# A change to a kernel

A Trainium2 kernel in raw Bass. Each change is traced through the code before it is run; then its result is given, and at the end why.

## The inputs

From the reference program:

~~~python
D_MODEL = 1024
BATCH = 1
SEQ = 256
DEPTH = 1
DEC_BATCH = 8
DEC_SEQ = 1
PAST_LEN = 1024
PAGE_SIZE = 128
N_HEADS = 16
N_KV_HEADS = 2
HEAD_DIM = 64
GROUP = N_HEADS // N_KV_HEADS
WINDOW = 128
ATTN_W = N_HEADS * HEAD_DIM
KV_W = N_KV_HEADS * HEAD_DIM
D_RNN = 1280
N_RNN_BLOCKS = 10
RNN_BLOCK = D_RNN // N_RNN_BLOCKS
CONV_W = 4
LRU_C = 8.0
N_EXPERTS = 32
TOP_K = 4
D_FF = 1024
SWIGLU_LIMIT = 7.0
SWIGLU_ALPHA = 1.702
MOE_BLOCK = 128
LN_EPS = 1e-5
DEEPNORM_ALPHA = (2 * DEPTH) ** 0.25
DEEPNORM_BETA = (8 * DEPTH) ** -0.25
PROJ_SPLITS = [ATTN_W, KV_W, KV_W, D_RNN, D_RNN, D_MODEL, D_MODEL]
PROJ_W = sum(PROJ_SPLITS)
kernel_name = "hybrid_swa_rglru_moe_deepnorm_step"
~~~

The reference program's inputs, by name, type and shape:

~~~text
x_prompt: float32 [1, 256, 1024]
x_sample: float32 [8, 1, 1024]
cache_k: float32 [1, 8, 128, 2, 64]
cache_v: float32 [1, 8, 128, 2, 64]
state_conv: float32 [1, 8, 3, 1280]
state_h: float32 [1, 8, 1280]
w_in: float32 [1, 1024, 5888]
attn_sinks: float32 [1, 16]
conv_w: float32 [1, 4, 1280]
conv_b: float32 [1, 1280]
rg_wa: float32 [1, 10, 128, 128]
rg_ba: float32 [1, 1280]
rg_wx: float32 [1, 10, 128, 128]
rg_bx: float32 [1, 1280]
rg_lambda: float32 [1, 1280]
w_attn_out: float32 [1, 1024, 1024]
w_rnn_out: float32 [1, 1280, 1024]
w_out: float32 [1, 1024, 1024]
ln1_g: float32 [1, 1024]
ln1_b: float32 [1, 1024]
w_router: float32 [1, 1024, 32]
b_router: float32 [1, 32]
w_up: float32 [1, 32, 1024, 2048]
b_up: float32 [1, 32, 2048]
w_down: float32 [1, 32, 1024, 1024]
b_down: float32 [1, 32, 1024]
ln2_g: float32 [1, 1024]
ln2_b: float32 [1, 1024]
~~~

## The kernel

This version passes the check below. Parts that the changes do not touch are left out, as marked.

~~~python
from contextlib import ExitStack
import numpy as np
import concourse.bass as bass
from concourse import mybir
F32 = mybir.dt.float32
F32R = mybir.dt.float32r
I32 = mybir.dt.int32
ALU = mybir.AluOpType
ACT = mybir.ActivationFunctionType
AX = mybir.AxisListType
P = 128
D = 1024
SEQ, DECB = 256, 8
T = SEQ + DECB
KD = D // P
TILES = [(0, 128), (128, 128), (256, 8)]
# ... lines 17 to 23 left out
NE, TOPK, DFF = 32, 4, 1024
FT = 2 * DFF // P
# ... lines 26 to 32 left out
MAXOVER = 16
NB = NE + MAXOVER
NCOL = NB + 2
BIG = 4096.0
INVALID = 1e30
RING = 6
SLOT = 2048
SPLITS = 4
UPC = 8
NG = 4
# ... lines 43 to 47 left out
C_OV = C_SLOPE + 1
C_EIDX = C_OV + MAXOVER
C_W = C_EIDX + 1
# ... lines 51 to 94 left out
    for n, (name, idx, _, _) in enumerate(tiles):
# ... lines 96 to 108 left out
def build(nc, a):
    chunks, tiles, order, NPC = plan()
    NCH = len(chunks)
    CH_AO, CH_RO, CH_OUT, CH_LN, CH_BUP = NPC, NPC + 4, NPC + 12, NPC + 16, NPC + 17
    NT1 = len(tiles)
    N_GATES = max(n for n in range(NT1) if tiles[n][0] == "i") + 1
    def flat(name):
        ap = a[name]
        return ap[0]
    with ExitStack() as whole:
        def sb(name, shape, dt=F32, scope=whole):
            return scope.enter_context(nc.sbuf_tensor(name, shape, dt))
        def sem(name):
            return whole.enter_context(nc.semaphore(name))
        bank = [whole.enter_context(nc.psum_tensor(f"bank{i}", [P, 512], F32)) for i in range(8)]
        const = sb("const", [P, C_W])
        ident = const[:, C_ID:C_ID + P]
        stack = const[:, C_STACK:C_STACK + CAP]
# ... lines 127 to 133 stand in the diff
        bup = sb("bup", [P, FT, NB])
        tablei = sb("tablei", [1, NB + 2], I32)
        ones = sb("ones", [P, P])
        stats = sb("stats", [P, 3, 12])
        mv = sb("mv", [P, 3, 2])
        sd = sb("sd", [P, 3])
        rstd = sb("rstd", [P, 3])
        warm = sb("warm", [P, 1])
        epsc = sb("epsc", [P, 1])
        early = ExitStack()
        xT = sb("xT", [P, KD, T], scope=early)
# ... lines 145 to 192 left out
        rt = rgf[:, 0:768].rearrange("p (i t e) -> p i t e", i=8, t=3)
        lgt = rgf[:, 768:864].rearrange("p (t e) -> p t e", t=3)
        m8 = rgf[:, 864:888].rearrange("p (t e) -> p t e", t=3)
        rsm = rgf[:, 888:900].rearrange("p (i t) -> p i t", i=4)
        posmT = rgf[0:NE, 900:900 + T]
        ov = rgf[0:NE, 1164:1172]
        selm = rgf[0:NE, 1172:1172 + NB]
# ... lines 200 to 204 left out
        hi = sb("hi", [P, SPLITS, SLOT], F32R, scope=late)
        lo = sb("lo", [P, SPLITS, SLOT], F32R, scope=late)
# ... lines 207 to 209 left out
        xh = sb("xh", [P, 3, D], F32R, scope=late)
        xl = sb("xl", [P, 3, D], F32R, scope=late)
# ... lines 212 to 219 left out
        yT = sb("yT", [P, KD, T], scope=late)
# ... lines 221 to 230 left out
        loaded = [sem(f"loaded{i}") for i in range(RING)]
# ... lines 232 to 289 left out
        top_ready = sem("top_ready")
        exp_ready = sem("exp_ready")
        mask_ready = sem("mask_ready")
        count_done = sem("count_done")
        over_ready = sem("over_ready")
        start_done = sem("start_done")
        route_ready = sem("route_ready")
        route_turned = sem("route_turned")
        routeT_ready = sem("routeT_ready")
        table_done = sem("table_done")
        table_ready = sem("table_ready")
        v = sem("v")
        vm = sem("vm")
        onehot_ready = sem("onehot_ready")
        gated_ready = sem("gated_ready")
        gathered = sem("gathered")
        gx_ready = sem("gx_ready")
        gx_turned = sem("gx_turned")
        gated_turned = sem("gated_turned")
        gt_ready = sem("gt_ready")
        xh_ready = sem("xh_ready")
        xl_ready = sem("xl_ready")
        xg_ready = sem("xg_ready")
        split_free = sem("split_free")
        hi_ready = sem("hi_ready")
        lo_ready = sem("lo_ready")
# ... lines 316 to 323 left out
        y_ready = sem("y_ready")
        combined = sem("combined")
        added = sem("added")
        y_cleared = sem("y_cleared")
# ... lines 328 to 334 stand in the diff
        def loads(c):
            return sum(2 if chunks[x][0] == "ln1" else 1 for x in range(c % RING, min(c + 1, NCH), RING)) \
                + sum(2 if (x - NCH) % 12 < UPC else 1 for x in range(NCH, c + 1) if x % RING == c % RING)
        def chunk_ready(e, c):
            e.wait_ge(loaded[c % RING], 16 * loads(c))
        def low_ready(e, i, b):
            if i in ON_POOL:
                e.wait_ge(lo_pool_ready, b * len(ON_POOL) + (ON_POOL.index(i) + 1))
            else:
                e.wait_ge(lo_ready, b * len(ON_DVE) + (ON_DVE.index(i) + 1))
# ... lines 345 to 347 left out
        LOADED0 = [16 * loads(NCH + i) for i in range(12)]
        PER_BLOCK = [16 * (loads(NCH + i + 12) - loads(NCH + i)) for i in range(12)]
        block = whole.enter_context(nc.Block())
        @block.sync
        def _(sp):
            win = flat("w_in").rearrange("(k p) n -> p k n", p=P)
            wao = flat("w_attn_out").rearrange("(k p) n -> p k n", p=P)
            wro = flat("w_rnn_out").rearrange("(k p) n -> p k n", p=P)
            wout = flat("w_out").rearrange("(k p) n -> p k n", p=P)
            w_up = a["w_up"].rearrange("l e d (h j n) -> (l e d) h j n", h=2, j=NG)
            w_down = a["w_down"].rearrange("l e d n -> (l e d) n")
            def used(c):
                if c < NPC:
                    sp.wait_ge(tile_done, max(n for n in range(NT1) if tiles[n][2] == c) + 1)
                elif c < CH_RO:
                    sp.wait_ge(out_done, 2 * (c - CH_AO) + 2)
                elif c < CH_OUT:
                    sp.wait_ge(out_done, 8 + c - CH_RO + 1)
                elif c < CH_LN:
                    sp.wait_ge(mix_done, 3)
# ... lines 368 to 374 stand in the diff
            sp.dma_start(xtok[0:DECB, 2, :], a["x_sample"][:, 0, :]).then_inc(s_x, 16)
            for c, (kind, at0) in enumerate(chunks):
                if c >= RING:
                    used(c - RING)
                if kind == "win":
                    pieces = [(slot(c).rearrange("p (k n) -> p k n", k=KD), win[:, :, at0:at0 + 256])]
                elif kind in ("wa", "wx"):
                    pieces = [(slot(c)[:, 0:DR].rearrange("p (n d) -> p n d", n=RT),
                               flat("rg_" + kind).rearrange("n c d -> c n d"))]
                elif kind == "wao":
                    pieces = [(slot(c).rearrange("p (k n) -> p k n", k=KD), wao[:, :, at0:at0 + 256])]
                elif kind == "wro":
                    pieces = [(slot(c)[:, 0:DR].rearrange("p (k n) -> p k n", k=RT), wro[:, :, at0:at0 + P])]
                elif kind == "wout":
                    pieces = [(slot(c).rearrange("p (k n) -> p k n", k=2), wout[:, at0:at0 + 2, :])]
                elif kind == "ln1":
                    pieces = [(slot(c)[:, 0:D], a["ln1_g"].partition_broadcast(P)),
                              (slot(c)[:, D:2 * D], a["ln1_b"].partition_broadcast(P))]
                else:
                    pieces = [(slot(c)[0:NE, :], flat("b_up"))]
                for dst, src in pieces:
                    sp.dma_start(dst, src).then_inc(loaded[c % RING], 16)
            def moe_chunk(i, row0):
                c = NCH + i
                if i < UPC:
                    j, half = i // 2, i % 2
                    for h in range(2):
                        src = w_up[bass.ds(row0 + half * 512, 512), h, j, :].rearrange("(k p) n -> p k n", p=P)
                        dst = slot(c).rearrange("p (k h n) -> p k h n", k=4, h=2)[:, :, h, :]
                        sp.dma_start(dst, src).then_inc(loaded[c % RING], 16)
                    return
                src = w_down[bass.ds(row0 + (i - UPC) * 256, 256), :].rearrange("(k p) n -> p k n", p=P)
                dst = slot(c).rearrange("p (k n) -> p k n", k=2)
                sp.dma_start(dst, src).then_inc(loaded[c % RING], 16)
            for i in range(12):
                if i < RING:
                    used(NCH + i - RING)
                else:
                    low_ready(sp, i - RING, 0)
                moe_chunk(i, 0)
            sp.wait_ge(table_ready, 1)
            blocks = sp.value_load(tablei[0:1, NB:NB + 1], min_val=NE, max_val=NB)
            with sp.Fori(1, blocks) as b:
                e = sp.value_load(tablei[0:1, bass.ds(b, 1)], min_val=0, max_val=NE - 1)
                row0 = e * D
                before = b - 1
                for i in range(12):
                    if i < RING:
                        low_ready(sp, 12 + i - RING, before)
# ... lines 424 to 433 stand in the diff
                sp.dma_start(dst, xtok[0:n, t, :]).then_inc(y_out, 16)
            sp.wait_ge(y_out, 48)
        @block.gpsimd
        def _(pool):
# ... lines 438 to 456 left out
            blocks = pool.value_load(tablei[0:1, NB:NB + 1], min_val=NE, max_val=NB)
            with pool.Fori(0, blocks) as b:
                for i in ON_POOL:
                    pool.wait_ge(hi_ready, b * 12 + (i + 1))
                    pool.tensor_tensor(lo[:, i % SPLITS, :], slot(NCH + i), hi[:, i % SPLITS, :].bitcast(F32),
                                       ALU.subtract).then_inc(lo_pool_ready, 1)
        @block.scalar
        def _(act):
# ... lines 465 to 473 left out
            act.dma_start(sink[:, :], a["attn_sinks"].partition_broadcast(P)).then_inc(s_misc, 16)
# ... lines 475 to 479 left out
            act.dma_start(wr[:, :, :], flat("w_router").rearrange("(k p) e -> p k e", p=P)).then_inc(s_bd, 16)
            act.dma_start(brb[:, :], a["b_router"].partition_broadcast(P)).then_inc(s_bd, 16)
            def turned_x(g, frm, ready, done):
                act.wait_ge(ready, g + 1)
                if g < 4:
                    t, d0 = g // 2, 4 * (g % 2)
                    act.activation(xT[:, d0:d0 + 4, t * P:(t + 1) * P],
                                   bank[frm][:, :].rearrange("p (d n) -> p d n", d=4), ACT.Copy).then_inc(done, 1)
                else:
                    act.activation(xT[:, :, SEQ:T], bank[frm][:, 0:64].rearrange("p (d n) -> p d n", d=KD),
                                   ACT.Copy).then_inc(done, 1)
            for g in range(5):
                turned_x(g, g, x_turned, xT_ready)
            def exps(h):
                act.wait_ge(max_ready, h + 1)
                for blk in range(2):
                    last = act.activation(lg[:, h % 2, blk, :], lg[:, h % 2, blk, :], ACT.Exp,
                                          bias=negm[:, blk, h:h + 1], accum_out=rsum[:, blk, h:h + 1])
                last.then_inc(probs_ready, 1)
            for what, n in order:
                if what == "tile":
                    name, idx, _, _ = tiles[n]
# ... lines 502 to 510 left out
                    elif name in ("r", "i"):
# ... lines 512 to 514 left out
                        ins = act.activation((rg if name == "r" else ig)[:, idx, :], ps, ACT.Identity,
                                             bias=par[:, col:col + 1])
# ... lines 517 to 519 left out
                elif what == "kvturn":
                    act.wait_ge(lam_in, 1)
                    act.activation(lamt[:, 2, :], lamt[:, 1, :], ACT.Exp, scale=-1.0).then_inc(lam_exp, 1)
# ... lines 523 to 525 left out
                    act.activation(ktok[:, :], bank[6][:, 256:384], ACT.Copy).then_inc(kv_ready, 1)
                    act.activation(kv8[:, :, :], bank[7][0:DECB, 0:256].rearrange("p (b n) -> p b n", b=2), ACT.Copy)\
                        .then_inc(kv_ready, 1)
                elif what == "step":
                    h = n - 1
                    if 0 <= h < NH:
# ... lines 532 to 534 left out
                        act.activation(pT[:, h % 2, :], bank[6][:, 0:384], ACT.Copy).then_inc(pT_ready, 1)
                    h = n - 2
                    if 0 <= h < NH:
                        act.wait_ge(pv_done, h + 1)
                        act.activation(otok[:, :, h * HD:(h + 1) * HD],
                                       bank[7][:, (h % 4) * P:(h % 4 + 1) * P].rearrange("p (b n) -> p b n", b=2),
                                       ACT.Copy).then_inc(o_ready, 1)
                    if n < NH:
                        exps(n)
                    if n == NH + 1:
                        act.wait_ge(den_in, 1)
                        act.activation(esk[:, :, :], esk[:, :, :], ACT.Exp).then_inc(sinkexp, 1)
                elif what == "parturn":
                    pass
                elif what == "gate" and n == 0:
                    act.wait_ge(tile_evac, N_GATES)
                    act.activation(rg[:, :, :], rg[:, :, :], ACT.Sigmoid).then_inc(gates_done, 1)
# ... lines 552 to 557 left out
                    act.activation(ig[:, :, :], ig[:, :, :], ACT.Sigmoid).then_inc(gates_done, 1)
# ... lines 559 to 575 left out
                else:
                    if n == 0:
                        for j in range(2):
                            act.wait_ge(s_kt, j + 1)
                            act.activation(kcT[:, 4 * j:4 * j + 4, :],
                                           bank[4 + j][:, :].rearrange("p (b n) -> p b n", b=4), ACT.Copy)\
                                .then_inc(s_kte, 1)
                    elif n == 1:
                        act.wait_ge(s_sm, 1)
                        act.activation(slog, slog, ACT.Exp).then_inc(s_ex, 1)
                        act.activation(srow[:, 1, :], srow[:, 1, :], ACT.Exp).then_inc(s_ex, 1)
                    elif n == 2:
                        act.wait_ge(s_ptt, 1)
                        act.activation(pTs, bank[4][:, 0:P].rearrange("p (b h) -> p b h", b=DECB), ACT.Copy)\
                            .then_inc(s_pte, 1)
            act.wait_ge(tile_evac, NT1)
            act.activation(ga[:, :, :], ga[:, :, :], ACT.Sigmoid).then_inc(gates_done, 1)
            act.activation(gb[:, :, :], gb[:, :, :], ACT.Sigmoid).then_inc(gates_done, 1)
            for g, (c0, w) in enumerate(((0, 512), (512, 512), (1024, 256))):
                act.wait_ge(pack_turned, g + 1)
                act.activation(rows[:, c0:c0 + w], bank[5 + g][0:20, 0:w], ACT.Copy).then_inc(rows_ready, 1)
            def root(t, ready, done):
# ... lines 598 to 612 stand in the diff
                act.wait_ge(gathered, count)
                for h in range(2):
                    ins = act.activation(gx[:, h * 512:(h + 1) * 512], bank[6 + h][:, :], ACT.Copy)
                ins.then_inc(gx_ready, 1)
            def take_turned(count):
                act.wait_ge(gx_turned, count)
                for h in range(2):
                    ins = act.activation(xg[:, 4 * h:4 * h + 4, :],
                                         bank[6 + h][:, :].rearrange("p (d n) -> p d n", d=4), ACT.Copy)
                ins.then_inc(xg_ready, 1)
            def take_gt(count):
                act.wait_ge(gated_turned, count)
                act.activation(gt[:, :], bank[7][:, 0:T], ACT.Copy).then_inc(gt_ready, 1)
            def take_y(before):
                act.wait_ge(split_free, before * 12 + SPLITS)
                for j in range(2):
                    act.activation(ysb[:, j * 512:(j + 1) * 512], bank[4 + j][:, :], ACT.Copy).then_inc(y_ready, 1)
# ... lines 630 to 640 stand in the diff
                        act.wait_ge(hT_done, b * NG + (j - 1))
                    act.activation(hsb[:, j % 2, :], bank[j % 2][:, :], ACT.Copy).then_inc(up_taken, 1)
                def sigmoid(j):
# ... lines 644 to 673 stand in the diff
            for t in range(3):
                root(t, var2_ready, sd2_ready)
        @block.tensor
        def _(pe):
            pe.wait_ge(s_const, 16)
            pe.wait_ge(s_x, 48)
            def turn_x(g, to, done):
                if g < 4:
                    t, d0 = g // 2, 4 * (g % 2)
                    for j in range(4):
                        last = pe.transpose(bank[to][:, j * P:(j + 1) * P], xtok[:, t, (d0 + j) * P:(d0 + j + 1) * P],
                                            ident)
                else:
                    for d in range(KD):
                        last = pe.transpose(bank[to][:, d * 8:d * 8 + 8], xtok[0:DECB, 2, d * P:(d + 1) * P],
# ... lines 689 to 724 left out
            for what, n in order:
                if what == "tile":
                    name, idx, c, half = tiles[n]
# ... lines 728 to 805 left out
            for m in range(16):
# ... lines 807 to 810 left out
                if m < 8:
                    c, half = CH_AO + m // 2, m % 2
                    w, src, kk = slot(c).rearrange("p (k n) -> p k n", k=KD), oT, KD
                else:
                    c, half = CH_RO + m - 8, 0
# ... lines 816 to 831 left out
            def mix_tile(t, k0, k1):
                t0, n = TILES[t]
                for k in range(k0, k1):
                    chunk_ready(pe, CH_OUT + k // 2)
                    w = slot(CH_OUT + k // 2).rearrange("p (k n) -> p k n", k=2)
                    for h in range(2):
                        last = pe.matmul(mix[t][h][0:n, :], ga[:, k, t0:t0 + n],
                                         w[:, k % 2, h * 512:(h + 1) * 512], start=k == 0, stop=k == KD - 1)
                if k1 == KD:
                    last.then_inc(mix_done, 1)
            def logits(t):
                t0, n = TILES[t]
                pe.wait_ge(x1T_ready, (2, 4, 5)[t])
                for k in range(KD):
                    last = pe.matmul(bank[LOGITS[t]][0:n, 0:NE], xT[:, k, t0:t0 + n], wr[:, k, :],
                                     start=k == 0, stop=k == KD - 1)
                last.then_inc(logits_done, 1)
            mix_tile(0, 0, KD)
            mix_tile(1, 0, KD)
            pe.wait_ge(x1_ready, 1)
            turn_x(0, TURN_TO[0], x1_turned)
            turn_x(1, TURN_TO[1], x1_turned)
            mix_tile(2, 0, KD // 2)
            pe.wait_ge(s_bd, 32)
            logits(0)
# ... lines 857 to 867 stand in the diff
                for u in range(t):
                    pe.matmul(bank[6][0:n, t * NE:(t + 1) * NE], ones[:, 0:n], mask(u, P), start=u == 0, stop=False)
                pe.matmul(bank[6][0:n, t * NE:(t + 1) * NE], const[0:n, C_TRI:C_TRI + n], mask(t, n),
                          start=t == 0, stop=True)
            for t, (t0, n) in enumerate(TILES):
# ... lines 873 to 875 left out
            pe.matmul(bank[7][0:NE, 8:9], const[0:NE, C_TRI:C_TRI + NE], ov[:, 1:2], start=True, stop=True)
            pe.matmul(bank[7][0:1, 16:17], ov[:, 1:2], ones[0:NE, 0:1], start=True, stop=True).then_inc(start_done, 1)
            pe.wait_ge(route_ready, 3)
            for t, (t0, n) in enumerate(TILES):
                pe.transpose(bank[0][0:NE, t0:t0 + n], rt[0:n, 6, t, :], ident[0:n, 0:n])
                last = pe.transpose(bank[1][0:NE, t0:t0 + n], rt[0:n, 7, t, :], ident[0:n, 0:n])
            last.then_inc(route_turned, 1)
            pe.wait_ge(routeT_ready, 1)
            for t, (t0, n) in enumerate(TILES):
# ... lines 885 to 894 stand in the diff
            pe.wait_ge(table_ready, 1)
            blocks = pe.value_load(tablei[0:1, NB:NB + 1], min_val=NE, max_val=NB)
            def gather(h):
                for part, x in ((0, xh), (1, xl)):
                    for t, (_, n) in enumerate(TILES):
# ... lines 900 to 905 left out
            def turn_gathered(count):
                pe.wait_ge(gx_ready, count)
                for d in range(KD):
# ... lines 909 to 911 left out
            def turn_gates():
                for t, (t0, n) in enumerate(TILES):
                    last = pe.transpose(bank[7][:, t0:t0 + n], gated[0:n, t, :], ident[0:n, 0:n])
                last.then_inc(gated_turned, 1)
            def combine(tiles_, added_before):
                for d in tiles_:
                    if d >= 2:
# ... lines 919 to 932 stand in the diff
                    j, half = i // 2, i % 2
                    if j >= 2 and half == 0:
                        pe.wait_ge(up_taken, b * NG + (j - 1))
                    h_ = hi[:, i % SPLITS, :].rearrange("p (k n) -> p k n", k=4)
                    l_ = lo[:, i % SPLITS, :].rearrange("p (k n) -> p k n", k=4)
                    pe.wait_ge(hi_ready, b * 12 + (i + 1))
                    for k in range(4):
                        pe.matmul(bank[j % 2][:, :], xg[:, 4 * half + k, :], h_[:, k, :],
                                  start=half == 0 and k == 0, stop=False)
                    low_ready(pe, i, b)
                    for k in range(4):
                        last = pe.matmul(bank[j % 2][:, :], xg[:, 4 * half + k, :], l_[:, k, :],
                                         start=False, stop=half == 1 and k == 3)
                    last.then_inc(split_free, 1)
                def down(i):
                    pe.wait_ge(at_ready, b * NG + (i - UPC + 1))
                    for part, src in ((0, hi), (1, lo)):
                        if part == 0:
                            pe.wait_ge(hi_ready, b * 12 + (i + 1))
# ... lines 952 to 959 left out
                    last.then_inc(split_free, 1)
                def turn_up(j):
                    pe.wait_ge(up_taken, b * NG + (j + 1))
                    pe.wait_ge(hT_taken, b * NG + (j + 1))
# ... lines 964 to 970 left out
                pe.wait_ge(gated_ready, b + 1)
# ... lines 972 to 998 left out
                down(11)
            pe.wait_ge(gated_ready, blocks + 1)
            pe.wait_ge(xg_ready, blocks + 1)
            turn_gates()
# ... lines 1003 to 1009 stand in the diff
                    o = bank[2 * t + h][0:n, :]
                    pe.matmul(o, gateT[:, t0:t0 + n], bdown[:, h * 512:(h + 1) * 512], start=True, stop=False)
                    for j in range(4):
                        last = pe.matmul(o[:, j * P:(j + 1) * P], yT[:, 4 * h + j, t0:t0 + n], ident,
# ... lines 1014 to 1016 left out
        def _(dve):
            steps = [0]
            def link(ins):
                steps[0] += 1
                ins.then_inc(v, 1)
                dve.wait_ge(v, steps[0])
            link(dve.memset(warm[:, :], 0.0))
# ... lines 1024 to 1057 left out
            def softmax_head(h):
# ... lines 1059 to 1065 left out
                dve.tensor_reduce(rmax[:, h % 2, :], lg[:, h % 2, :, :], AX.X, ALU.max).then_inc(scores_taken, 1)
# ... lines 1067 to 1106 left out
            for what, n in order:
# ... lines 1108 to 1118 left out
                elif what == "sample" and n == 1:
# ... lines 1120 to 1130 left out
                    dve.tensor_tensor(slog, slog, srow[:, 0, :].unsqueeze(2).broadcast_to([NH, DECB, P]),
                                      ALU.subtract).then_inc(s_sm, 1)
# ... lines 1133 to 1138 left out
                elif what == "sample" and n == 3:
                    dve.wait_ge(s_pv, 1)
                    ps = bank[5][:, 0:P].rearrange("p (b h) -> p b h", b=DECB)
                    for g in range(2):
                        for q in range(2):
                            dst = oT[q * 64:q * 64 + 64, 4 * g:4 * g + 4, SEQ:T].rearrange("p f b -> p b f")
# ... lines 1145 to 1148 left out
                if what == "step" and n == NH + 1:
                    dve.wait_ge(probs_ready, NH)
                    dve.wait_ge(max_ready, NH)
                    dve.tensor_tensor(esk[:, :, :], negm[:, :, :],
                                      sink[:, :].unsqueeze(1).broadcast_to([P, 2, NH]), ALU.add).then_inc(den_in, 1)
# ... lines 1154 to 1162 left out
            for m in range(16):
# ... lines 1164 to 1167 left out
                else:
# ... lines 1169 to 1171 left out
                    dve.tensor_tensor(ga[:, f, :], ga[:, f, :], gb[:, f, :], ALU.add).then_inc(merged_ready, 1)
# ... lines 1173 to 1180 left out
            def normalise(t, sd_sem, g_row, b_row, done):
                n = TILES[t][1]
                x = xtok[0:n, t, :]
                dve.wait_ge(sd_sem, t + 1)
                link(dve.reciprocal(rstd[0:n, t:t + 1], sd[0:n, t:t + 1]))
                link(dve.tensor_scalar(x, x, mv[0:n, t, 0:1], rstd[0:n, t:t + 1], ALU.subtract, ALU.mult))
                link(dve.tensor_tensor(x, x, g_row[0:n, :], ALU.mult))
                dve.tensor_tensor(x, x, b_row[0:n, :], ALU.add).then_inc(done, 1)
            R = lambda i, t, n: rt[0:n, i, t, :]
            def select(t):
                n = TILES[t][1]
                dve.wait_ge(logits_done, t + 1)
                l = lgt[0:n, t, :]
                v4 = m8[0:n, t, TOPK - 1:TOPK]
                link(dve.tensor_tensor(l, bank[LOGITS[t]][0:n, 0:NE], brb[0:n, :], ALU.add))
                link(dve.max(m8[0:n, t, :], l))
                dve.tensor_scalar(rsm[0:n, 0, t:t + 1], m8[0:n, t, 0:1], -1.0, None, ALU.mult).then_inc(top_ready, 1)
                dve.tensor_scalar(R(1, t, n), l, v4, None, ALU.is_equal)
                link(dve.tensor_scalar(R(0, t, n), l, v4, None, ALU.is_gt))
                link(dve.tensor_reduce(rsm[0:n, 1, t:t + 1], R(0, t, n), AX.X, ALU.add))
                link(dve.tensor_scalar(rsm[0:n, 1, t:t + 1], rsm[0:n, 1, t:t + 1], -1.0, float(TOPK),
                                       ALU.mult, ALU.add))
                link(dve.tensor_tensor_scan(R(2, t, n), ones[0:n, 0:NE], R(1, t, n), 0.0, ALU.mult, ALU.add))
# ... lines 1204 to 1209 stand in the diff
            for t in range(3):
                dve.wait_ge(mix_done, t + 1)
                moments(t, mixed[t], var_ready)
                normalise(t, sd_ready, slot(CH_LN)[:, 0:D], slot(CH_LN)[:, D:2 * D], x1_ready)
# ... lines 1214 to 1234 stand in the diff
                src, dst = (j, j + 1) if j < 4 else (4, 1)
                ins = dve.scalar_tensor_tensor(out=ov[:, dst:dst + 1], in0=count, scalar=float(j * CAP),
                                               in1=ov[:, src:src + 1], op0=ALU.is_gt, op1=ALU.add)
                if j < 4:
# ... lines 1239 to 1244 stand in the diff
            link(dve.tensor_copy(ov[:, 5:6], bank[7][0:NE, 8:9]))
            link(dve.tensor_tensor(ov[:, 6:7], ov[:, 5:6], ov[:, 1:2], ALU.add))
            link(dve.tensor_scalar(ohw[:, 0, :], oi, ov[:, 5:6], None, ALU.is_ge))
            link(dve.scalar_tensor_tensor(out=ohw[:, 1, :], in0=oi, scalar=ov[:, 6:7], in1=ohw[:, 0, :],
                                          op0=ALU.is_lt, op1=ALU.mult))
            link(dve.tensor_scalar(ohw[:, 2, :], oi, ov[:, 5:6], None, ALU.subtract))
            link(dve.tensor_scalar(ohw[:, 2, :], ohw[:, 2, :], -float(CAP), -float(CAP), ALU.mult, ALU.add))
            dve.memset(negj[:, 0:NE], 0.0)
# ... lines 1253 to 1278 stand in the diff
                    ins = dve.tensor_scalar(onehot[0:n, t, CAP:2 * CAP], iota[0:n, 0:CAP], posb[0:n, col, t], None, ALU.is_equal)
                ins.then_inc(done, 1)
            def gates(col, done):
                for t, (_, n) in enumerate(TILES):
                    ins = dve.tensor_scalar(gated[0:n, t, :], iota[0:n, :], posb[0:n, col, t], gateb[0:n, col, t],
                                            ALU.is_equal, ALU.mult)
                ins.then_inc(done, 1)
            def add(d, count):
                dve.wait_ge(combined, count)
# ... lines 1288 to 1306 stand in the diff
                    o = glin[:, j % 2, :, :]
                    chain(dve.tensor_tensor(o, ps[:, :, 0:CAP],
                                            bup[:, 4 * j:4 * j + 4, bass.ds(b, 1)].broadcast_to([P, 4, CAP]), ALU.add))
                    dve.tensor_tensor(o, o, ps[:, :, CAP:P], ALU.add).then_inc(hT_taken, 1)
                    dve.wait_ge(hT_taken, b * NG + (j + 3))
                    dve.tensor_scalar(o[:, 0:2, :], o[:, 0:2, :], LIMIT, None, ALU.min).then_inc(glu_ready, 1)
                    dve.tensor_scalar(o[:, 2:4, :], o[:, 2:4, :], LIMIT + 1, None, ALU.min).then_inc(lin_ready, 1)
                def activate(j):
                    dve.wait_ge(sig_ready, b * NG + (j + 1))
                    dve.wait_ge(lin_ready, b * NG + (j + 1))
# ... lines 1317 to 1319 left out
                    chain(dve.scalar_tensor_tensor(out=o, in0=glin[:, j % 2, 2:4, :], scalar=1.0 - LIMIT, in1=o,
                                                   op0=ALU.max, op1=ALU.mult))
                    chain(dve.tensor_copy(high, o))
                    dve.tensor_tensor(low, o, high.bitcast(F32), ALU.subtract).then_inc(at_ready, 1)
# ... lines 1324 to 1366 stand in the diff
OUTS = [("o_yp", (1, SEQ, D)), ("o_ys", (DECB, 1, D)), ("o_kp", (1, 1, WIN, NKV, HD)), ("o_vp", (1, 1, WIN, NKV, HD)),
        ("o_cp", (1, 1, CONV - 1, DR)), ("o_hp", (1, 1, DR)), ("o_ks", (1, DECB, WIN, NKV, HD)),
        ("o_vs", (1, DECB, WIN, NKV, HD)), ("o_cs", (1, DECB, CONV - 1, DR)), ("o_hs", (1, DECB, DR))]
def kernel(**inputs):
# ... lines 1371 to 1382 left out
    return tuple(r.results[0]["out_" + name] for name, _ in OUTS)
~~~

## The check

Each version is built for the chip and then run in the instruction-level simulator with its race detector on. The run must end, and the outputs must be finite and agree with the reference within bounds. A version can fail by a data race, a semaphore race, a deadlock, NaN or inf, wrong values, a read of memory that it has not written, or a refusal by the build. The simulator fills memory that was never written with NaN and refuses most reads of bytes that still belong to an earlier tile.

## Change 1, to the kernel above

~~~diff
--- before.py
+++ after.py
@@ -127,7 +127,8 @@
         iota = const[:, C_IOTA:C_IOTA + P]
         raw = sb("raw", [P, RING, SLOT])
         xtok = sb("xtok", [P, 3, D])
-        bdown = raw[0:NE, 1, 0:D]
+        ln2 = raw[:, NCH % RING, :]
+        bdown = raw[0:NE, (NCH + 1) % RING, 0:D]
         gateT = sb("gateT", [NE, T])
         posb = sb("posb", [P, NCOL, 3])
         gateb = sb("gateb", [P, NCOL, 3])
@@ -328,7 +329,7 @@
         final_done = sem("final_done")
         var2_ready = sem("var2_ready")
         sd2_ready = sem("sd2_ready")
-        ln2_loaded = sem("ln2_loaded")
+        biases_loaded = sem("biases_loaded")
         fin_ready = sem("fin_ready")
         def slot(c):
             return raw[:, c % RING, :]
@@ -368,7 +369,7 @@
                 elif c == CH_LN:
                     sp.wait_ge(x1_ready, 3)
                 else:
-                    sp.wait_ge(table_done, 1)
+                    sp.wait_ge(table_done, 2)
             sp.dma_start(const[:, :], a["consts"]).then_inc(s_const, 16)
             for t in range(2):
                 sp.dma_start(xtok[:, t, :], a["x_prompt"][0, t * P:(t + 1) * P, :]).then_inc(s_x, 16)
@@ -424,10 +425,12 @@
                     else:
                         low_ready(sp, i - RING, b)
                     moe_chunk(i, row0)
-            sp.wait_ge(split_free, blocks * 12 + SPLITS)
-            sp.dma_start(raw[:, 0, 0:D], a["ln2_g"].partition_broadcast(P)).then_inc(ln2_loaded, 16)
-            sp.dma_start(raw[:, 0, D:2 * D], a["ln2_b"].partition_broadcast(P)).then_inc(ln2_loaded, 16)
-            sp.dma_start(bdown, flat("b_down")).then_inc(ln2_loaded, 16)
+            last_block = blocks - 1
+            low_ready(sp, 12 - RING, last_block)
+            sp.dma_start(ln2[:, 0:D], a["ln2_g"].partition_broadcast(P)).then_inc(loaded[NCH % RING], 16)
+            sp.dma_start(ln2[:, D:2 * D], a["ln2_b"].partition_broadcast(P)).then_inc(loaded[NCH % RING], 16)
+            low_ready(sp, 13 - RING, last_block)
+            sp.dma_start(bdown, flat("b_down")).then_inc(biases_loaded, 16)
             for t, (t0, n) in enumerate(TILES):
                 sp.wait_ge(fin_ready, t + 1)
                 dst = a["o_yp"][0, t0:t0 + n, :] if t < 2 else a["o_ys"][:, 0, :]
@@ -598,15 +601,27 @@
                 n = TILES[t][1]
                 act.wait_ge(ready, t + 1)
                 act.activation(sd[0:n, t:t + 1], mv[0:n, t, 1:2], ACT.Sqrt, bias=epsc[0:n, :]).then_inc(done, 1)
+            def exponentials(t):
+                n = TILES[t][1]
+                act.wait_ge(top_ready, t + 1)
+                act.activation(rt[0:n, 5, t, :], lgt[0:n, t, :], ACT.Exp, bias=rsm[0:n, 0, t:t + 1])\
+                    .then_inc(exp_ready, 1)
             for t, (_, n) in enumerate(TILES):
                 root(t, var_ready, sd_ready)
                 for g in ((0, 1), (2, 3), (4,))[t]:
                     turned_x(g, TURN_TO[g], x1_turned, x1T_ready)
                 act.activation(xh[0:n, t, :], xtok[0:n, t, :], ACT.Copy).then_inc(xh_ready, 1)
-            for t, (_, n) in enumerate(TILES):
-                act.wait_ge(top_ready, t + 1)
-                act.activation(rt[0:n, 5, t, :], lgt[0:n, t, :], ACT.Exp, bias=rsm[0:n, 0, t:t + 1])\
-                    .then_inc(exp_ready, 1)
+                if t == 1:
+                    exponentials(0)
+                    exponentials(1)
+            exponentials(2)
+            act.activation(warm[:, :], warm[:, :], ACT.Sigmoid)
+            def split(i, b):
+                c = NCH + i
+                act.wait_ge(split_free, b * 12 + (i + 1))
+                act.wait_ge(loaded[c % RING], b * PER_BLOCK[i] + LOADED0[i])
+                act.activation(hi[:, i % SPLITS, :], slot(c), ACT.Copy).then_inc(hi_ready, 1)
+            split(0, 0)
             act.wait_ge(table_ready, 1)
             blocks = act.value_load(tablei[0:1, NB:NB + 1], min_val=NE, max_val=NB)
             def take_gather(count):
@@ -630,11 +645,6 @@
             take_gather(1)
             take_turned(1)
             with act.Fori(0, blocks) as b:
-                def split(i):
-                    c = NCH + i
-                    act.wait_ge(split_free, b * 12 + (i + 1))
-                    act.wait_ge(loaded[c % RING], b * PER_BLOCK[i] + LOADED0[i])
-                    act.activation(hi[:, i % SPLITS, :], slot(c), ACT.Copy).then_inc(hi_ready, 1)
                 def take_up(j):
                     act.wait_ge(split_free, b * 12 + (SPLITS + 2 * j + 2))
                     if j >= 2:
@@ -644,30 +654,29 @@
                     act.wait_ge(glu_ready, b * NG + (j + 1))
                     act.activation(sig[:, j % 2, :, :], glin[:, j % 2, 0:2, :], ACT.Sigmoid, scale=SALPHA)\
                         .then_inc(sig_ready, 1)
-                act.activation(warm[:, :], warm[:, :], ACT.Sigmoid)
-                split(0)
-                split(1)
-                split(2)
+                split(1, b)
+                split(2, b)
+                split(3, b)
                 take_y(b)
-                split(3)
-                split(4)
+                split(4, b)
                 take_up(0)
-                split(5)
+                split(5, b)
                 take_gt(b + 2)
-                split(6)
+                split(6, b)
                 take_up(1)
-                split(7)
+                split(7, b)
                 sigmoid(0)
-                split(8)
+                split(8, b)
                 take_up(2)
-                split(9)
+                split(9, b)
                 sigmoid(1)
-                split(10)
+                split(10, b)
                 sigmoid(2)
                 take_up(3)
-                split(11)
+                split(11, b)
                 take_gather(b + 2)
                 sigmoid(3)
+                split(0, b + 1)
                 take_turned(b + 2)
             take_y(blocks)
             take_gt(blocks + 2)
@@ -857,11 +866,13 @@
             pe.wait_ge(x1_ready, 2)
             turn_x(2, TURN_TO[2], x1_turned)
             turn_x(3, TURN_TO[3], x1_turned)
-            mix_tile(2, KD // 2, KD)
+            mix_tile(2, KD // 2, KD - 2)
             logits(1)
+            mix_tile(2, KD - 2, KD)
             pe.wait_ge(x1_ready, 3)
             turn_x(4, TURN_TO[4], x1_turned)
             logits(2)
+            pe.sem_inc(split_free, SPLITS)
             pe.wait_ge(mask_ready, 3)
             mask = lambda t, n: rt[0:n, 4, t, :]
             for t, (t0, n) in enumerate(TILES):
@@ -885,10 +896,11 @@
                 pe.matmul(bank[2][0:n, t * NB:(t + 1) * NB], posmT[:, t0:t0 + n], selm[:, :], start=True, stop=False)
                 pe.matmul(bank[2][0:n, t * NB:(t + 1) * NB], ones[0:NE, 0:n], negj[:, :], start=False, stop=True)
                 pe.matmul(bank[3][0:n, t * NB:(t + 1) * NB], gateT[:, t0:t0 + n], selm[:, :], start=True, stop=True)
-            pe.matmul(bank[7][0:1, 32:32 + NB], const[0:NE, C_EIDX:C_EIDX + 1], selm[:, :], start=True, stop=True)
+            last = pe.matmul(bank[7][0:1, 32:32 + NB], const[0:NE, C_EIDX:C_EIDX + 1], selm[:, :], start=True, stop=True)
+            last.then_inc(table_done, 1)
             chunk_ready(pe, CH_BUP)
             for f in range(FT):
-                bk, o = (5, f * NB) if f < 8 else (6, (f - 8) * NB)
+                bk, o = (0, f * NB) if f < 8 else (1, (f - 8) * NB)
                 last = pe.matmul(bank[bk][:, o:o + NB], slot(CH_BUP)[0:NE, f * P:(f + 1) * P], selm[:, :],
                                  start=True, stop=True)
             last.then_inc(table_done, 1)
@@ -919,14 +931,13 @@
                         pe.wait_ge(added, added_before + (d - 1))
                     pe.matmul(bank[CBANK[d % 2]][:, 0:T], ysb[:, d * P:(d + 1) * P], gt[:, :], start=True, stop=True)\
                         .then_inc(combined, 1)
+            pe.sem_inc(gated_turned, 1)
             pe.wait_ge(onehot_ready, 1)
             pe.wait_ge(xh_ready, 3)
             pe.wait_ge(xl_ready, 3)
             gather(0)
             gather(1)
             turn_gathered(1)
-            pe.sem_inc(split_free, SPLITS)
-            pe.sem_inc(gated_turned, 1)
             pe.wait_ge(y_cleared, 2)
             with pe.Fori(0, blocks) as b:
                 def up(i):
@@ -1003,7 +1014,7 @@
             pe.wait_ge(gt_ready, blocks + 1)
             pe.wait_ge(y_ready, blocks * 2 + 2)
             combine(range(KD), blocks * 8)
-            pe.wait_ge(ln2_loaded, 48)
+            pe.wait_ge(biases_loaded, 16)
             pe.wait_ge(added, blocks * 8 + 8)
             for t, (t0, n) in enumerate(TILES):
                 for h in range(2):
@@ -1204,6 +1215,19 @@
                 link(dve.scalar_tensor_tensor(out=R(3, t, n), in0=R(2, t, n), scalar=rsm[0:n, 1, t:t + 1],
                                               in1=R(1, t, n), op0=ALU.is_le, op1=ALU.mult))
                 dve.tensor_tensor(R(4, t, n), R(0, t, n), R(3, t, n), ALU.add).then_inc(mask_ready, 1)
+            def softmax(t):
+                n = TILES[t][1]
+                dve.wait_ge(mask_ready, t + 1)
+                dve.wait_ge(exp_ready, t + 1)
+                link(dve.tensor_tensor(R(5, t, n), R(5, t, n), R(4, t, n), ALU.mult))
+                link(dve.tensor_reduce(rsm[0:n, 2, t:t + 1], R(5, t, n), AX.X, ALU.add))
+                link(dve.reciprocal(rsm[0:n, 3, t:t + 1], rsm[0:n, 2, t:t + 1]))
+                link(dve.tensor_scalar(R(7, t, n), R(5, t, n), rsm[0:n, 3, t:t + 1], None, ALU.mult))
+            def low_tokens(t):
+                n = TILES[t][1]
+                dve.wait_ge(xh_ready, t + 1)
+                dve.tensor_tensor(xl[0:n, t, :], xtok[0:n, t, :], xh[0:n, t, :].bitcast(F32), ALU.subtract)\
+                    .then_inc(xl_ready, 1)
             chunk_ready(dve, CH_LN)
             dve.wait_ge(s_bd, 32)
             mixed = [(bank[4], bank[5]), (bank[6], bank[7]), (bank[2], bank[3])]
@@ -1214,21 +1238,15 @@
                 if t == 1:
                     select(0)
                     dve.memset(onehot[:, :, :].bitcast(F32), 0.0)
-            select(1)
+                    low_tokens(0)
+                    select(1)
+            softmax(0)
+            softmax(1)
+            low_tokens(1)
+            dve.memset(yT[:, :, :], 0.0)
             select(2)
-            dve.memset(yT[:, :, :], 0.0)
-            dve.wait_ge(mask_ready, 3)
-            for t, (_, n) in enumerate(TILES):
-                dve.wait_ge(exp_ready, t + 1)
-                link(dve.tensor_tensor(R(5, t, n), R(5, t, n), R(4, t, n), ALU.mult))
-                link(dve.tensor_reduce(rsm[0:n, 2, t:t + 1], R(5, t, n), AX.X, ALU.add))
-                link(dve.reciprocal(rsm[0:n, 3, t:t + 1], rsm[0:n, 2, t:t + 1]))
-                link(dve.tensor_scalar(R(7, t, n), R(5, t, n), rsm[0:n, 3, t:t + 1], None, ALU.mult))
+            softmax(2)
             dve.wait_ge(count_done, 1)
-            for t, (_, n) in enumerate(TILES):
-                link(dve.scalar_tensor_tensor(out=R(6, t, n), in0=bank[6][0:n, t * NE:(t + 1) * NE], scalar=BIG,
-                                              in1=R(4, t, n), op0=ALU.add, op1=ALU.mult))
-                dve.tensor_scalar(R(6, t, n), R(6, t, n), BIG, None, ALU.subtract).then_inc(route_ready, 1)
             count = bank[7][0:NE, 0:1]
             link(dve.tensor_scalar(ov[:, 2:3], count, float(CAP), None, ALU.is_gt))
             for j in range(2, 5):
@@ -1239,6 +1257,10 @@
                     link(ins)
                 else:
                     ins.then_inc(over_ready, 1)
+            for t, (_, n) in enumerate(TILES):
+                link(dve.scalar_tensor_tensor(out=R(6, t, n), in0=bank[6][0:n, t * NE:(t + 1) * NE], scalar=BIG,
+                                              in1=R(4, t, n), op0=ALU.add, op1=ALU.mult))
+                dve.tensor_scalar(R(6, t, n), R(6, t, n), BIG, None, ALU.subtract).then_inc(route_ready, 1)
             dve.wait_ge(start_done, 1)
             dve.wait_ge(over_ready, 1)
             oi = const[0:NE, C_OV:C_OV + MAXOVER]
@@ -1253,26 +1275,18 @@
             dve.tensor_tensor(negj[:, NE:NB], ohw[:, 2, :], ohw[:, 1, :], ALU.mult)
             dve.tensor_copy(selm[:, 0:NE], ident[0:NE, 0:NE])
             dve.tensor_copy(selm[:, NE:NB], ohw[:, 1, :])
-            dve.wait_ge(xh_ready, 3)
-            for t, (_, n) in enumerate(TILES):
-                dve.tensor_tensor(xl[0:n, t, :], xtok[0:n, t, :], xh[0:n, t, :].bitcast(F32), ALU.subtract)\
-                    .then_inc(xl_ready, 1)
-            dve.memset(bank[4][:, :], 0.0).then_inc(y_cleared, 1)
             dve.wait_ge(route_turned, 1)
             dve.tensor_copy(posmT[:, :], bank[0][0:NE, 0:T])
             dve.tensor_copy(gateT[:, :], bank[1][0:NE, 0:T]).then_inc(routeT_ready, 1)
+            low_tokens(2)
+            for y in range(2):
+                dve.memset(bank[4 + y][:, :], 0.0).then_inc(y_cleared, 1)
             dve.wait_ge(table_done, 1)
             for t, (_, n) in enumerate(TILES):
                 dve.tensor_copy(posb[0:n, 1:1 + NB, t], bank[2][0:n, t * NB:(t + 1) * NB])
                 dve.tensor_copy(gateb[0:n, 1:1 + NB, t], bank[3][0:n, t * NB:(t + 1) * NB])
-            for half in range(2):
-                dst = bup[:, :, :].rearrange("p (j h f) n -> p j h f n", j=NG, h=2)[:, :, half, :, :]
-                dve.tensor_scalar(dst, bank[5 + half][:, 0:8 * NB].rearrange("p (j f n) -> p j f n", j=NG, f=2),
-                                  float(half), None, ALU.add)
             dve.tensor_copy(tablei[0:1, 0:NB], bank[7][0:1, 32:32 + NB])
             link(dve.tensor_scalar(tablei[0:1, NB:NB + 1], bank[7][0:1, 16:17], float(NE), None, ALU.add))
-            dve.memset(bank[5][:, :], 0.0).then_inc(y_cleared, 1)
-            dve.wait_ge(y_cleared, 2)
             dve.wait_ge(s_out, 16 * N_OUT)
             def one_hot(col, done):
                 for t, (_, n) in enumerate(TILES):
@@ -1288,19 +1302,29 @@
                 dve.tensor_tensor(yT[:, d, :], yT[:, d, :], bank[CBANK[d % 2]][:, 0:T], ALU.add)\
                     .then_inc(added, 1)
             one_hot(bass.ds(1, 1), onehot_ready)
+            gates(bass.ds(0, 1), gated_ready)
             dve.sem_inc(hT_taken, 2)
             dve.sem_inc(table_ready, 1)
+            dve.wait_ge(table_done, 2)
+            for half in range(2):
+                dst = bup[:, :, :].rearrange("p (j h f) n -> p j h f n", j=NG, h=2)[:, :, half, :, :]
+                dve.tensor_scalar(dst, bank[half][:, 0:8 * NB].rearrange("p (j f n) -> p j f n", j=NG, f=2),
+                                  float(half), None, ALU.add)\
+                    .then_inc(v, 1)
+            steps[0] += 2
+            dve.wait_ge(v, steps[0])
             blocks = dve.value_load(tablei[0:1, NB:NB + 1], min_val=NE, max_val=NB)
+            def split(i, b):
+                dve.wait_ge(hi_ready, b * 12 + (i + 1))
+                dve.tensor_tensor(lo[:, i % SPLITS, :], slot(NCH + i), hi[:, i % SPLITS, :].bitcast(F32),
+                                  ALU.subtract).then_inc(lo_ready, 1)
+            split(0, 0)
             with dve.Fori(0, blocks) as b:
                 inner = [0]
                 def chain(ins):
                     inner[0] += 1
                     ins.then_inc(vm, 1)
                     dve.wait_ge(vm, b * CHAIN + inner[0])
-                def split(i):
-                    dve.wait_ge(hi_ready, b * 12 + (i + 1))
-                    dve.tensor_tensor(lo[:, i % SPLITS, :], slot(NCH + i), hi[:, i % SPLITS, :].bitcast(F32),
-                                      ALU.subtract).then_inc(lo_ready, 1)
                 def clamp(j):
                     dve.wait_ge(hT_done, b * NG + (j + 1))
                     ps = bank[2 + j % 2][:, :].rearrange("p (f n) -> p f n", f=4)
@@ -1324,43 +1348,41 @@
                 def adds(*tiles_):
                     for d in tiles_:
                         add(d, b * 8 + (d + 1))
-                split(0)
-                split(1)
-                dve.wait_ge(gated_turned, b + 1)
-                gates(bass.ds(b, 1), gated_ready)
-                split(3)
-                split(4)
+                split(1, b)
+                split(3, b)
+                split(4, b)
+                split(5, b)
+                clamp(0)
+                adds(0, 1)
                 dve.wait_ge(gathered, b + 1)
                 one_hot(bass.ds(b + 2, 1), onehot_ready)
-                split(5)
-                clamp(0)
-                adds(0, 1)
                 adds(2)
-                split(7)
+                split(7, b)
                 activate(0)
                 clamp(1)
                 adds(3, 4)
-                split(8)
+                split(8, b)
                 adds(5)
                 activate(1)
                 adds(6)
-                split(9)
+                split(9, b)
                 clamp(2)
                 adds(7)
                 activate(2)
                 clamp(3)
-                split(11)
+                split(11, b)
                 activate(3)
+                split(0, b + 1)
+                dve.wait_ge(gated_turned, b + 2)
+                gates(bass.ds(b + 1, 1), gated_ready)
                 assert inner[0] == CHAIN
-            dve.wait_ge(gated_turned, blocks + 1)
-            gates(bass.ds(blocks, 1), gated_ready)
             for d in range(KD):
                 add(d, blocks * 8 + (d + 1))
-            dve.wait_ge(ln2_loaded, 48)
+            dve.wait_ge(loaded[NCH % RING], blocks * PER_BLOCK[0] + LOADED0[0])
             for t in range(3):
                 dve.wait_ge(final_done, t + 1)
                 moments(t, (bank[2 * t], bank[2 * t + 1]), var2_ready)
-                normalise(t, sd2_ready, raw[:, 0, 0:D], raw[:, 0, D:2 * D], fin_ready)
+                normalise(t, sd2_ready, ln2[:, 0:D], ln2[:, D:2 * D], fin_ready)
 INS = ["x_prompt", "x_sample", "cache_k", "cache_v", "state_conv", "state_h", "w_in", "attn_sinks", "conv_w", "conv_b",
        "rg_wa", "rg_ba", "rg_wx", "rg_bx", "rg_lambda", "w_attn_out", "w_rnn_out", "w_out", "ln1_g", "ln1_b",
        "w_router", "b_router", "w_up", "b_up", "w_down", "b_down", "ln2_g", "ln2_b"]
~~~

### Trace

**Step 1. Hunks in order.**
- `ln2` becomes slot `NCH % RING`, `bdown` slot `(NCH + 1) % RING`. `ln2_loaded` becomes `biases_loaded`.
- `used` waits `table_done` 2 for the `CH_BUP` chunk.
- The SP tail loads ln2 and b_down after `low_ready(6 / 7, last_block)`. ln2 counts on `loaded[NCH % RING]`.
- ACT: `exponentials(0)` and `(1)` run at t == 1. `split(0, 0)` precedes `table_ready`, and each block ends with `split(0, b + 1)`.
- PE: `logits(1)` sits inside `mix_tile(2)`. `split_free` is raised after `logits(2)`. `table_done` is raised twice. The b_up matmuls move from banks 5/6 to 0/1. `gated_turned` is raised earlier.
- DVE: `softmax`, `low_tokens`, yT and bank 4/5 memsets are reordered. Overflow counting precedes R(6). `gates(0)` and `split(0, 0)` precede the loop. The bup copy follows `table_ready`. The in-block order changes.

**Step 2. Tail loads.** Chunk 6 occupies slot `(NCH + 6) % 6 = NCH % 6`, so ln2 overwrites chunk 6 of the last block. `low_ready(sp, 6, last_block)` waits for the low split, which itself waited for `hi_ready`, so both readers are finished. Slot `NCH + 1` and chunk 7 match likewise.

The slot takes chunks 0 and 6, two DMAs each, so `PER_BLOCK[0]` is 64. The two ln2 DMAs add 32, exactly what chunk 0 of a block numbered `blocks` would add. ACT's trailing `split(0, blocks)` and DVE's final wait ask for `blocks * PER_BLOCK[0] + LOADED0[0]`, which is therefore reached. b_down has its own semaphore and a wait of 16.

**Step 3. Ring of split buffers.** Chunk n of the global count waits `split_free >= n + 1`. With the initial 4, that means n - 3 chunks used, so hi[n % 4]'s former occupant n - 4 is finished. At b = 0, n = 0, 1, 2, 3 need 1 to 4, all supplied. At the block end n = 12 needs 13, met by `down(8)`, whose own `at_ready` wait is for activation 0. For the last trip `12 * blocks + 1` is met in the same way. `take_y(blocks)` needs `12 * blocks + 4`, supplied by all downs. No circular wait appears.

**Step 4. Early hi write.** Does `hi[:, 0]` overwrite early-scope data? `pe.sem_inc(split_free, SPLITS)` is not itself tied to matmul completion; the Trainium skill's PSUM page warns of just this for sequencer increments. However ACT runs `exponentials(2)` first, whose `top_ready` 3 follows `logits_done` 3, an increment attached to the matmul. Readers of xT and ga on PE are thus complete. Whether slot 0 of hi lies over rgf or an output DMA's source depends on allocations left out. The same holds for the earlier xl and yT writes.

**Step 5. `logits(1)` inside the open group of banks 2/3.** A start flag in bank 2 or 3 would clear that group's bits. `LOGITS` is unseen, but the old code issued `logits(1)` right after `mix_tile(2)` with no wait on DVE's read of banks 2/3. A logits bank of 2 or 3 would have raced there, and the old version passes. That rules those banks out.

**Step 6. Front-end waits.** DVE at t = 1 runs `select(0)`, `low_tokens(0)`, `select(1)`. The latter needs `logits_done` 2. PE gets there needing `x1_ready` 2 and `x1T_ready` 4. ACT supplies the latter at t = 1 before `exponentials`, which need `top_ready` 2 from `select(1)`. Nothing there needs `mix_done` 3. `softmax(t)` waits mask and exp counts. Progress is assured.

**Step 7. Routing order.** `over_ready` now comes before R(6). R(6) reads bank 6 while PE writes bank 7, and b_up no longer writes bank 6. `gather(0)` on bank 6 follows `onehot_ready`, later on DVE. The `y_cleared` memsets of banks 4/5 both precede PE's wait for 2.

**Step 8. Gates and one-hot.** `gates(0)` precedes the loop and gives `gated_ready` 1. Block b ends with `gates(b + 1)` after `gated_turned >= b + 2`: one seed plus b + 1 turns. After the loop the count is blocks + 1, as PE asks. The in-block one-hot now follows `clamp(0)`; PE's gather position is left out.

**Step 9. b_up in banks 0/1, write side.** PE writes them after `pe.wait_ge(routeT_ready, 1)`, which DVE raises on the copy from bank 1, after the copy from bank 0. That side is ordered.

**Step 10. b_up in banks 0/1, read side.** DVE's order is: `one_hot`, raising `onehot_ready`; `gates(0)`, raising `gated_ready`; increments of `hT_taken` and `table_ready`; `dve.wait_ge(table_done, 2)`; then `tensor_scalar` reading `bank[half]`, raising only `v`. Who next writes bank 0? In block 0, `up(0)` has j = 0, half = 0 and runs `pe.matmul(bank[j % 2][:, :], xg..., h_..., start=...)`, covering all of bank 0.

Can some wait of PE cover the DVE read?
- `table_ready` 1, `onehot_ready` 1 and `gated_ready` 1 are all raised before the read.
- `xh_ready`, `xl_ready` and `y_cleared` 2 are older still.
- `gx_ready` and `xg_ready` come from ACT, which saw DVE only up to `table_ready`.
- `hi_ready` 1 comes from ACT's `split(0, 0)`, issued even before `table_ready`. The load behind it has no DVE tie after the read.
- `hT_taken` starts with the seed of 2, also before the read.

The first wait reflecting the read is `low_ready(pe, 0, 0)`: DVE's `split(0, 0)` follows `dve.wait_ge(v, steps[0])`. In `up(0)` that wait stands after the four high-part matmuls. Those four matmuls into bank 0 are unordered against the DVE read of bank 0.

**Step 11. Bank 1 and bup itself.** `up(2)` is the first writer of bank 1, after `low_ready` for chunk 0, so bank 1 is covered. bup is read by DVE's `clamp` after the `v` wait. `steps[0] += 2` matches two increments.

**Step 12. Timing of the hole.** PE first does the gather, ACT copies, turning and copies again, so the DVE read usually finishes earlier. That is only elapsed time, no semaphore. Before the change the copies preceded `table_ready`, which provided the order. The Trainium skill also treats a matmul write and a VectorE read in one bank and quadrant as a collision.

**Step 13. Weighing.** Tail loads and front-end waits close on printed lines, and the ring counts close if the left-out block body uses its chunks in order. The overlays of step 4 remain unseen. The concrete fault is step 10: a write after read on bank 0 between PE's high matmuls of `up(0)` and DVE's first bup copy. A detector judging by synchronisation should report it at block 0. The forecast is a data race, with some room for a pass if only real overlap in time is caught.

Verdict before the run: it fails with a data race (chance of passing: 24 in 100).

### Result

The version failed with a data race.

~~~text
PsumBankConflict: PSUM bank conflict (core 0): PE WRITE(bank0) and the earlier DVE READ(bank0) both use PSUM bank 0, partitions 0-31, and nothing orders them: the earlier instruction is DVE instruction #354 and engine PE is only synchronized with DVE instructions through #350.
Prior Instruction I-3208 : DVE TensorScalarPtr wait:S[table_done]>=2 out=[dt.float32@bup_set:[[768, 128], [192, 4], [1, 96]]] in=[dt.float32@bank0_set:[[512, 128], [1, 384]], 0] op0=AluOpType.add reverse0=False op1=AluOpType.bypass reverse1=False apply_transpose=False is_tensor_scalar_addr=False is_scalar_tensor_tensor=False is_tensor_tensor_scan=False negate_second_output=False  update:S[v]++1
Current Instruction I-2209 :  PE Matmult wait:S[hi_ready]>=R[PE_tmp_2206] out=[dt.float32@bank0_set:[[512, 128], [1, 512]]] in=[dt.float32r@hi_set:[[8192, 128], [1, 512]], dt.float32r@xg_set:[[1024, 128], [1, 128]]] start_tensor_calc=True stop_tensor_calc=False tile_size=(128, 128) tile_position=(0, 0) 
~~~

## Trying a fix

Step 10 names this fault: the message's prior instruction, DVE #354, is the first bup copy of bank 0, and the current one is the first high matmul of `up(0)`, waiting on `hi_ready`. PE knows DVE only through #350. Attached increments that PE awaits before the loop supply the order, for bank 1 too.

~~~diff
--- before.py
+++ after.py
@@ -939,5 +939,5 @@
             gather(1)
             turn_gathered(1)
-            pe.wait_ge(y_cleared, 2)
+            pe.wait_ge(y_cleared, 4)
             with pe.Fori(0, blocks) as b:
                 def up(i):
@@ -1311,7 +1311,6 @@
                 dve.tensor_scalar(dst, bank[half][:, 0:8 * NB].rearrange("p (j f n) -> p j f n", j=NG, f=2),
                                   float(half), None, ALU.add)\
-                    .then_inc(v, 1)
-            steps[0] += 2
-            dve.wait_ge(v, steps[0])
+                    .then_inc(y_cleared, 1)
+            dve.wait_ge(y_cleared, 4)
             blocks = dve.value_load(tablei[0:1, NB:NB + 1], min_val=NE, max_val=NB)
             def split(i, b):
~~~

Two memsets and two bup copies now raise `y_cleared` to 4, so PE's wait before the loop covers both bank reads. DVE's own wait for 4 still guards bup before `clamp`. The copies need only `table_done` 2, raised by PE before that wait, so no circle arises. `v` loses two increments and two counts together. The remaining risk is a second fault in the loop or tail, which the run had not reached, such as the gather positions left out. Chance of passing: 80 in 100.

The patched version ran through, but was refused by a rule of the check.

~~~text
negative_wait: it waits on a semaphore against a negative constant, or a register that may be negative, for which a chip waits for ever: leave such a wait out: ['SP_tmp_357', 'SP_tmp_364']
~~~

### A second try, on top of the first

The first fault is gone: the patched version ran through, and a build rule that it hid now shows. The message names two SP registers, `SP_tmp_357` and `SP_tmp_364`, each in a wait whose value may be negative. The change adds two SP waits with computed counts: `low_ready(sp, 12 - RING, last_block)` and `low_ready(sp, 13 - RING, last_block)`, with `last_block = blocks - 1`. They multiply a difference, so the rule likely cannot bound them, though `blocks` is at least `NE`. A repair needs a count without subtraction that still proves chunks 6 and 7 read. `split_free` starts at 4 and gains 12 per block; after chunk 7 of the last block it is 4 + 12 * (blocks - 1) + 8 = blocks * 12. PE raises it behind its `low_ready` waits, so one wait covers both loads, still before the old `+ SPLITS` point.

~~~diff
--- before.py
+++ after.py
@@ -426,9 +426,7 @@
                         low_ready(sp, i - RING, b)
                     moe_chunk(i, row0)
-            last_block = blocks - 1
-            low_ready(sp, 12 - RING, last_block)
+            sp.wait_ge(split_free, blocks * 12)
             sp.dma_start(ln2[:, 0:D], a["ln2_g"].partition_broadcast(P)).then_inc(loaded[NCH % RING], 16)
             sp.dma_start(ln2[:, D:2 * D], a["ln2_b"].partition_broadcast(P)).then_inc(loaded[NCH % RING], 16)
-            low_ready(sp, 13 - RING, last_block)
             sp.dma_start(bdown, flat("b_down")).then_inc(biases_loaded, 16)
             for t, (t0, n) in enumerate(TILES):
~~~

`blocks * 12` has no subtraction and the form of the wait that stood there before, so the rule should accept it. The low splits of chunks 6 and 7 precede PE's increments, and those low splits follow the high ones, so both slots are free. `up(7)` needs neither tail load, so no circle arises. The simulation already ran through; what remains is the guess about how the rule bounds a register, and that the left-out block body uses its chunks in order. Chance of passing: 88 in 100.

The patched version passed the check.

The run confirms both patches together in the simulator; the patched version was not run on a chip. The first cures the race but also holds PE for the bank 1 copy; the second delays the ln2 loads until PE has used chunk 7. Its order rests on left-out block lines. The refusal is the check's, not a "build rule". "A count without subtraction" is unproven: `before = b - 1` feeds accepted waits in the SP loop.

## Why change 1 failed

The rule is in the message and in the Trainium skill's PSUM page: accesses by two engines to one bank and quadrant need a semaphore between them. That page reports errors and wrong reads when they overlap. Whether they would overlap on a chip was not run, and no wait in the code rules it out.

In the passing kernel the copies read banks 5 and 6 and stood before the bank 5 memset that raised `y_cleared`, and before `onehot_ready` and `table_ready`. PE waited for all three.

The second refusal has its own rule: the check must be able to see that a register in a wait is not negative. The refused counts were not negative in value, since `blocks` is at least `NE`, which is 32. So that refusal concerned how the count was formed, not the order it gave. The message names only registers; that they belong to the two `low_ready` waits is inferred from the diff, and the pass agrees with it.

The trace in hindsight. The forecast was right, and step 10 decided it. Step 4 leaves the overlays open, and step 5 infers the unseen `LOGITS` banks from the old version's pass. The patched version keeps both the early `split(0, 0)` and `logits(1)` inside the group and passes, which bears both out, for the simulator only. Step 2's order held when the first patch ran through, but the trace did not ask whether the check accepts the form of its `last_block` waits. The patched version passes with another wait there.

To carry over. When a PSUM result moves to other banks and its evacuation moves past the semaphores that released the next engine, list every wait of that bank's next writer before its first write, and check that one of them is raised by the copy or by something ordered after it, on whichever engine.
